# A change to a kernel

A Trainium2 kernel in Tile. Each change is traced through the code before it is run; then its result is given, and at the end why.

## The inputs

From the reference program:

~~~python
D_MODEL = 1024
BATCH = 1
SEQ = 512
DEPTH = 2
N_MIXERS = 2
N_CONV_LAYERS = (DEPTH + 1) // 2
N_MLA_LAYERS = DEPTH // 2
N_DENSE_LAYERS = (DEPTH + 1) // 2
N_MOE_LAYERS = DEPTH // 2
CONV_WIDTH = 3
N_HEADS = 8
QK_NOPE_DIM = 128
QK_ROPE_DIM = 64
QK_HEAD_DIM = QK_NOPE_DIM + QK_ROPE_DIM
V_HEAD_DIM = 128
Q_LORA_RANK = 384
KV_LORA_RANK = 256
ROPE_THETA = 10000.0
Q_BLOCK = 128
D_FF_DENSE = 2816
N_EXPERTS = 8
TOP_K = 2
D_FF_EXPERT = 2048
EPS = 1e-6
kernel_name = "hybrid_shortconv_mla_moe_trunk"
_drawn_inputs = setup_inputs
def setup_inputs(seed: int = 0) -> dict:
    key = jax.random.key(seed)
    ks = jax.random.split(key, 24)
    f32 = jnp.float32
    res_scale = (2 * DEPTH) ** -0.5
    def w(k, shape, fan_in, extra=1.0):
        return jax.random.normal(k, shape, f32) * (fan_in ** -0.5) * extra
    def gain(k, shape):
        return 1.0 + 0.02 * jax.random.normal(k, shape, f32)
    x = jax.random.normal(ks[0], (BATCH, SEQ, D_MODEL), f32)
    start = jax.random.randint(ks[1], (BATCH, 1), 0, 4096, dtype=jnp.int32)
    positions = (start + jnp.arange(SEQ, dtype=jnp.int32)[None, :]).astype(jnp.int32)
    return {
        "x": x,
        "positions": positions,
        "norm_mix": gain(ks[2], (DEPTH, D_MODEL)),
        "norm_ffn": gain(ks[3], (DEPTH, D_MODEL)),
        "conv_w_in": w(ks[4], (N_CONV_LAYERS, D_MODEL, 3 * D_MODEL), D_MODEL),
        "conv_w": w(ks[5], (N_CONV_LAYERS, CONV_WIDTH, D_MODEL), CONV_WIDTH),
        "conv_w_out": w(ks[6], (N_CONV_LAYERS, D_MODEL, D_MODEL), D_MODEL, res_scale),
        "mla_w_down": w(ks[7], (N_MLA_LAYERS, D_MODEL, Q_LORA_RANK + KV_LORA_RANK + QK_ROPE_DIM), D_MODEL),
        "mla_q_a_norm": gain(ks[8], (N_MLA_LAYERS, Q_LORA_RANK)),
        "mla_kv_a_norm": gain(ks[9], (N_MLA_LAYERS, KV_LORA_RANK)),
        "mla_w_uq": w(ks[10], (N_MLA_LAYERS, Q_LORA_RANK, N_HEADS * QK_HEAD_DIM), Q_LORA_RANK),
        "mla_w_ukv": w(ks[11], (N_MLA_LAYERS, KV_LORA_RANK, N_HEADS * (QK_NOPE_DIM + V_HEAD_DIM)), KV_LORA_RANK),
        "mla_q_norm": gain(ks[12], (N_MLA_LAYERS, QK_HEAD_DIM)),
        "mla_k_norm": gain(ks[13], (N_MLA_LAYERS, QK_HEAD_DIM)),
        "mla_w_o": w(ks[14], (N_MLA_LAYERS, N_HEADS * V_HEAD_DIM, D_MODEL), N_HEADS * V_HEAD_DIM, res_scale),
        "ffn_w_gate": w(ks[15], (N_DENSE_LAYERS, D_MODEL, D_FF_DENSE), D_MODEL),
        "ffn_w_up": w(ks[16], (N_DENSE_LAYERS, D_MODEL, D_FF_DENSE), D_MODEL),
        "ffn_w_down": w(ks[17], (N_DENSE_LAYERS, D_FF_DENSE, D_MODEL), D_FF_DENSE, res_scale),
        "moe_router": w(ks[18], (N_MOE_LAYERS, D_MODEL, N_EXPERTS), D_MODEL),
        "moe_w_gate": w(ks[19], (N_MOE_LAYERS, N_EXPERTS, D_MODEL, D_FF_EXPERT), D_MODEL),
        "moe_w_up": w(ks[20], (N_MOE_LAYERS, N_EXPERTS, D_MODEL, D_FF_EXPERT), D_MODEL),
        "moe_w_down": w(ks[21], (N_MOE_LAYERS, N_EXPERTS, D_FF_EXPERT, D_MODEL), D_FF_EXPERT, res_scale),
    }
def setup_inputs(seed=0):
    import zlib
    import numpy as np
    out = dict(_drawn_inputs(seed))
    spreads = {}
    factors = {'norm_ffn': 2.747,
     'mla_q_a_norm': 8.0,
     'mla_kv_a_norm': 7.525,
     'mla_q_norm': 8.0,
     'mla_k_norm': 8.0}
    for name, (base, spread) in spreads.items():
        noise = np.random.default_rng([zlib.crc32(name.encode()), seed]).standard_normal(out[name].shape)
        drawn = base * np.exp(spread * noise) if base else spread * noise
        out[name] = __import__('jax').numpy.asarray(drawn.astype(out[name].dtype))
    for name, factor in factors.items():
        out[name] = (out[name] * factor).astype(out[name].dtype)
    return out
~~~

## The kernel

This version passes the check below. Parts that the changes do not touch are left out, as marked.

~~~python
import math
from contextlib import ExitStack
from functools import partial
from itertools import chain
import concourse.bass as bass
import concourse.tile as tile
from concourse import mybir
from concourse.bass import ds
from concourse._compat import with_exitstack
F32 = mybir.dt.float32
F32R = mybir.dt.float32r
BF16 = mybir.dt.bfloat16
# ... lines 13 to 15 left out
AX = mybir.AxisListType
PSUM = bass.MemoryType.PSUM
DRAM = bass.MemoryType.DRAM
P = 128
T = 512
D = 1024
NB = D // P
TB = T // P
EPS = 1e-6
H = 8
NE = 8
CAP = 152
# ... lines 28 to 30 left out
CW = 2176
# ... lines 32 to 36 left out
V_QN = 61
V_KN = 62
NV = 63
class Stream:
    def __init__(self, nc, raw_pool, pool, chunks, ahead, raws):
# ... lines 42 to 45 left out
        self.raw, self.hi, self.lo = {}, {}, {}
# ... lines 47 to 64 left out
    def split_hi(self):
# ... lines 66 to 68 left out
        hi = self.pool.tile([P, wt], F32R, name="w_hi", tag="w_hi", bufs=self.ahead + 1)
        self.nc.scalar.copy(hi[:, :w], self.raw[k][:, :w])
        self.hi[k] = hi
        self.n_split += 1
    def split_lo(self):
# ... lines 74 to 76 left out
        lo = self.pool.tile([P, wt], lo_dt, name="w_lo", tag="w_lo", bufs=self.ahead + 1)
        self.nc.vector.tensor_tensor(lo[:, :w], self.raw.pop(k)[:, :w], self.hi[k][:, :w].bitcast(F32), ALU.subtract)
        self.lo[k] = lo
        self.n_lo += 1
    def split(self, parts=None):
# ... lines 82 to 86 left out
        raw = self.raw.pop(k)
        hi = self.hi[k] = self.pool.tile([P, CW], F32R, name="w_hi", tag="w_hi", bufs=self.ahead + 1)
        lo = self.lo[k] = self.pool.tile([P, CW], F32R, name="w_lo", tag="w_lo", bufs=self.ahead + 1)
# ... lines 90 to 92 left out
        for n in parts:
            s = slice(a, a + n)
            self.nc.scalar.copy(hi[:, s], raw[:, s])
            self.nc.vector.tensor_tensor(lo[:, s], raw[:, s], hi[:, s].bitcast(F32), ALU.subtract)
            a += n
            yield
    def chunk(self):
        self.k += 1
        if self.manual:
            return self.hi[self.k], self.lo[self.k]
        while self.n_split < min(self.k + self.ahead + 1, self.limit):
            while self.n_raw < min(self.n_split + self.raws, self.raw_limit):
                list(self.load())
            list(self.split())
        self.hi.pop(self.k - 1, None)
        self.lo.pop(self.k - 1, None)
        return self.hi[self.k], self.lo[self.k]
    def block(self):
# ... lines 111 to 115 left out
        return self.hi[self.k][:, s], self.lo[self.k][:, s]
# ... lines 117 to 122 left out
def hybrid_trunk_kernel(ctx, tc, xT_in, pos_in, vecs_in, rope_g, invf_in, ident_in, cst_in, info_in, dslot_in, gain_in,
# ... lines 124 to 127 left out
    tt = nc.vector.tensor_tensor
    ts = nc.vector.tensor_scalar
    stt = nc.vector.scalar_tensor_tensor
    cpool = ctx.enter_context(tc.tile_pool(name="cpool", bufs=1))
# ... lines 132 to 135 left out
    for n in ("h0", "h1", "h2", "o0", "h3", "o1", "o2", "o3"):
        i = int(n[1])
        chunks.append((w_hp[i], 2176, F32R) if n[0] == "h" else (w_o[i], 2048, F32R))
# ... lines 139 to 144 left out
    xT = right(ctx, "xtpool").tile([P, NB, T], F32, name="xT")
# ... lines 146 to 152 left out
    for kb in range(NB):
        next(first)
        if kb == 0:
            nc.sync.dma_start(vec, vecs_in)
        if kb == 5:
            next(first)
        nc.sync.dma_start(xT[:, kb, :], xT_in[:, kb, :])
    list(first)
# ... lines 161 to 174 left out
    def constants(pool):
# ... lines 176 to 190 left out
        tt(rt, rt, vec[:, V_FFN1:V_FFN1 + NB][:, :, None].to_broadcast([P, NB, NE]), ALU.mult)
# ... lines 192 to 206 left out
    def col(i):
        return vec[:, i:i + 1]
# ... lines 209 to 216 left out
    def rsqrt(out_t, m, tmp):
# ... lines 218 to 221 left out
        ts(tmp, tmp, -0.5, 1.5, op0=ALU.mult, op1=ALU.add)
# ... lines 223 to 229 left out
    def sumsq(acc, kb, src, pool):
        if kb == 0:
            act(acc, src, AF.Square)
        else:
            sq = pool.tile([P, T], F32, name="sq", tag="sq")
            act(sq, src, AF.Square)
            tt(acc, acc, sq, ALU.add)
    def split_x(xs, kb, g, pool):
        xh, xl, acc = xs
        act(xh[:, kb, :], xT[:, kb, :], AF.Copy, scale=col(g + kb))
        stt(xl[:, kb, :], xT[:, kb, :], col(g + kb), xh[:, kb, :].bitcast(F32), op0=ALU.mult, op1=ALU.subtract)
        sumsq(acc, kb, xT[:, kb, :], pool)
    def tok_sums(ps, acc):
        for tb in range(TB):
# ... lines 244 to 246 left out
    with tc.tile_pool(name="dn", bufs=1) as dn, tc.tile_pool(name="dt", bufs=2) as dt, \
            tc.tile_pool(name="dps", bufs=8, space=PSUM) as dps:
        def psum():
            return dps.tile([P, T], F32, name="ps", tag="ps")
        def norm_bcast(acc):
            ps = psum()
            mm(ps, ones, acc, start=True, stop=True)
            m = dt.tile([P, T], F32, name="t1")
            ts(m, ps, 1.0 / D, EPS, op0=ALU.mult, op1=ALU.add)
# ... lines 256 to 262 left out
        ps = psum()
# ... lines 264 to 266 left out
        rows0 = [psum() for _ in range(3)]
        first = chain(ws.split(parts[0]), ws.split(parts[1]))
        ws.manual = True
        for kb in range(NB):
            next(first)
            if kb == 5:
                next(first)
# ... lines 274 to 276 left out
        list(first)
# ... lines 278 to 284 left out
        for i in range(NB):
            pc, pu, pb = rows0 if i == 0 else [psum() for _ in range(3)]
            if i:
                row3(pc, NB, xs[0], xs[1])
                row3(pu, NB, xs[0], xs[1])
                row3(pb, NB, xs[0], xs[1])
            if i == 0:
                r = norm_bcast(xs[2])
                r2 = dn.tile([P, T], F32, name="r2")
                tt(r2, r, r, ALU.mult)
            c = dt.tile([P, T], F32, name="t1")
            tt(c, pc, r2, ALU.mult)
            vp = vpad[i % 2]
            tt(vp[:, 2:], pu, c, ALU.mult)
            y = dt.tile([P, T], F32, name="t2")
            act(y, vp[:, 0:T], AF.Copy, scale=col(V_CONV + i))
            stt(y, vp[:, 1:T + 1], col(V_CONV + 8 + i), y, op0=ALU.mult, op1=ALU.add)
            stt(y, vp[:, 2:T + 2], col(V_CONV + 16 + i), y, op0=ALU.mult, op1=ALU.add)
            b = dt.tile([P, T], F32, name="t1")
            tt(b, pb, r, ALU.mult)
            tt(y, y, b, ALU.mult)
            nc.scalar.copy(gh[:, i, :], y)
            tt(gl[:, i, :], y, gh[:, i, :].bitcast(F32), ALU.subtract)
            if i == 1:
                tables = rope_tables(tc, rope_pool, dt, pos_in, invf_in, rope_g)
                constants(dt)
        xs = new_xs()
        for fo in range(NB):
            ps = psum()
            row3(ps, NB, gh, gl)
            tt(xT[:, fo, :], ps, xT[:, fo, :], ALU.add)
            split_x(xs, fo, V_FFN0, dt)
        for half in range(2):
            ah = dn.tile([P, 11, T], F32R, name="ah")
            al = dn.tile([P, 11, T], F32R, name="al")
            for f in range(11):
                pg, pu = psum(), psum()
                row3(pg, NB, xs[0], xs[1])
                row3(pu, NB, xs[0], xs[1])
                if half == 0 and f == 0:
                    r = norm_bcast(xs[2])
                g = dt.tile([P, T], F32, name="t1")
                tt(g, pg, r, ALU.mult)
                act(g, g, AF.Silu)
                u = dt.tile([P, T], F32, name="t2")
                tt(u, pu, r, ALU.mult)
                tt(u, u, g, ALU.mult)
                nc.scalar.copy(ah[:, f, :], u)
                tt(al[:, f, :], u, ah[:, f, :].bitcast(F32), ALU.subtract)
            if half == 1:
                xs = new_xs()
            for fo in range(NB):
                ps = psum()
                row3(ps, 11, ah, al)
                tt(xT[:, fo, :], ps, xT[:, fo, :], ALU.add)
                if half == 1:
                    split_x(xs, fo, V_MIX1, dt)
    man = ExitStack()
    man.enter_context(tc.manual_schedule())
    ws.manual = True
    list(ws.load())
    mctx = ExitStack()
    mp = mctx.enter_context(tc.tile_pool(name="mp", bufs=1))
    mps = mctx.enter_context(tc.tile_pool(name="mps", bufs=8, space=PSUM))
    mt = mctx.enter_context(tc.tile_pool(name="mt", bufs=2))
    m1ctx = ExitStack()
    m1 = m1ctx.enter_context(tc.tile_pool(name="m1", bufs=1))
    def psum():
        return mps.tile([P, T], F32, name="ps", tag="ps")
    def small(shape, name, bufs=2):
        return spool.tile([P] + shape, F32, name=name, tag=f"s_{name}", bufs=bufs)
    def bc(ap, shape):
        return ap[:, :, None].to_broadcast(shape)
    def split_ps(hi, lo, ps, g=None):
        if g is None:
            nc.scalar.copy(hi, ps)
            tt(lo, ps, hi.bitcast(F32), ALU.subtract)
        else:
            act(hi, ps, AF.Copy, scale=g)
            stt(lo, ps, g, hi.bitcast(F32), op0=ALU.mult, op1=ALU.subtract)
# ... lines 365 to 379 stand in the diff
    m = cpool.tile([P, 12], F32, name="m12")
    rs = cpool.tile([P, 12], F32, name="rs12")
    r1sq = cpool.tile([P, 4], F32, name="r1sq")
    ssr = cpool.tile([P, 4], F32, name="ssr")
    sc2 = cpool.tile([P, 8], F32, name="sc2")
    r1, s_cq, s_ckv = rs[:, 0:4], rs[:, 4:8], rs[:, 8:12]
    def down_mm():
# ... lines 387 to 392 stand in the diff
        if i in (0, 3):
            act(acc_kv if i else acc_q, ps, AF.Square)
        else:
            acc = acc_q if i < 3 else acc_kv
            sq = mt.tile([P, T], F32, name="sq", tag="p", bufs=3)
            act(sq, ps, AF.Square)
            tt(acc, acc, sq, ALU.add)
        stt(cl[:, i, :], ps, col(g), ch[:, i, :].bitcast(F32), op0=ALU.mult, op1=ALU.subtract)
    def token_scale(c, acc, n):
        ps = psum()
        tok_sums(ps[:, 0:4], acc)
        mc = m[:, c:c + 4]
        if c:
            tt(mc, ps[:, 0:4], r1sq, ALU.mult)
            ts(mc, mc, 1.0 / n, EPS, op0=ALU.mult, op1=ALU.add)
        else:
            ts(mc, ps[:, 0:4], 1.0 / n, EPS, op0=ALU.mult, op1=ALU.add)
        rsqrt_s(rs[:, c:c + 4], mc)
        if c:
            tt(rs[:, c:c + 4], rs[:, c:c + 4], r1, ALU.mult)
        else:
            tt(r1sq, r1, r1, ALU.mult)
    def rope(dst, src, nh, which):
        t = [tables[:, which, i, :, None, :].to_broadcast([P, TB, nh, 32]) for i in range(4)]
        a = mt.tile([P, TB, nh, 32], F32, name="ra", tag=f"ra{nh}", bufs=1)
        b = mt.tile([P, TB, nh, 32], F32, name="rb2", tag=f"rb{nh}", bufs=1)
        x1, x2 = src[:, :, :, 0:32], src[:, :, :, 32:64]
        tt(a, x1, t[0], ALU.mult)
        tt(b, x2, t[1], ALU.mult)
        tt(dst[:, :, :, 0:32], a, b, ALU.subtract)
        tt(a, x2, t[2], ALU.mult)
        tt(b, x1, t[3], ALU.mult)
        tt(dst[:, :, :, 32:64], a, b, ALU.add)
    b8 = [P, TB, 2]
    class Pair:
        def __init__(s, hp):
            s.hp = hp
            s.n_h, s.n_o = (0, 1, 2, 4)[hp], (3, 5, 6, 7)[hp]
            s.qT, s.kT = {}, {}
        def begin(s):
            s.q_sb = mp.tile([P, TB, 2, 192], F32, name="q_sb")
            s.k_sb = mp.tile([P, TB, 2, P], F32, name="k_sb")
            s.v = [mt.tile([P, TB, 2, P], F32R, name=n) for n in ("vh", "vl")]
            s.ssq, s.ssk = small([TB, 2], "ssq"), small([TB, 2], "ssk")
        def arenas(s):
# ... lines 438 to 462 stand in the diff
            ps = psum()[:, 0:384]
            for kc in range(3):
                w_s = slice(kc * 384, (kc + 1) * 384)
# ... lines 466 to 471 stand in the diff
                act(junk, ps[:, h * 192:(h + 1) * 192], AF.Square, accum_out=s.ssq[:, tb, h:h + 1])
        def k_scales(s):
            s_k, a_k = small([TB, 2], "s_k"), small([TB, 2], "a_k")
            ssk = s.ssk
            tt(ssk, ssk, bc(sc2[:, 4:8], b8), ALU.mult)
            tt(ssk, ssk, bc(ssr, b8), ALU.add)
# ... lines 478 to 491 stand in the diff
        def q_scales(s):
# ... lines 493 to 518 stand in the diff
            rp = slice(64 * h, 64 * h + 64)
            ps = psum()
            i = 0
            for a, b in ((0, 0), (0, 1), (1, 0)):
                mm(ps[:, 0:n], s.qT[h][a][:, q_s], s.kT[h][b][:, 0:n], start=i == 0, stop=False)
                i += 1
# ... lines 525 to 537 stand in the diff
            ts(s.p[:, 0:n], s.p[:, 0:n], s.rsum, None, op0=ALU.mult)
            return s.p
        def probs(s, qb, p):
            if qb == 0:
                s.pt = [mp.tile([P, TB, T], F32R, name=n) for n in ("pth", "ptl")]
            n = (qb + 1) * P
            q_s = slice(qb * P, n)
# ... lines 545 to 552 stand in the diff
            for kb in range(TB):
                k_s = slice(kb * P, T)
# ... lines 555 to 561 stand in the diff
                b_s = slice((2 * fo + h) * P, (2 * fo + h + 1) * P)
                mm(ps, wh[:, b_s], s.o[0][:, h, :], start=h == 0, stop=False)
                mm(ps, wh[:, b_s], s.o[1][:, h, :], start=False, stop=False)
                mm(ps, wl[:, b_s], s.o[0][:, h, :], start=False, stop=h == 1)
# ... lines 566 to 634 stand in the diff
        def put(i, *fs):
            f[i].extend(fs)
        kv, q = [[partial(g, tb) for tb in range(TB)] for g in (nxt.kv, nxt.q)] if nxt else (None, None)
        o = [partial(prv.out_row, fo) for fo in range(NB)] if prv else None
# ... lines 639 to 651 stand in the diff
            put(0, nxt.begin, kv[0], kv[1])
            put(1, kv[2], kv[3], q[0])
            put(2, q[1], nxt.k_scales, q[2], o[0])
            put(3, q[3], o[1], nxt.q_rope, o[2])
            put(4, nxt.tr_kr, nxt.q_scales, partial(nxt.tr_k, 0), o[3])
            put(5, partial(nxt.tr_q, 0), nxt.tr_qr, o[4])
            put(6, o[5], o[6])
            put(7, o[7])
        else:
            put(2, o[0])
            put(3, o[1], o[2])
# ... lines 663 to 699 stand in the diff
    mraw = ctx.enter_context(tc.tile_pool(name="mraw", bufs=1, reuse_waits="tile"))
    wmoe = ctx.enter_context(tc.tile_pool(name="wmoe", bufs=1, reuse_waits="tile"))
    fp = ctx.enter_context(tc.tile_pool(name="fp", bufs=2, reuse_waits="tile"))
    octx, pctx = ExitStack(), ExitStack()
    ot = octx.enter_context(tc.tile_pool(name="ot", bufs=2, reuse_waits="tile"))
    ips = ctx.enter_context(tc.tile_pool(name="ips", bufs=1, space=PSUM, reuse_waits="tile"))
    lps = pctx.enter_context(tc.tile_pool(name="lps", bufs=1, space=PSUM, reuse_waits="tile"))
    ops = pctx.enter_context(tc.tile_pool(name="ops", bufs=5, space=PSUM, reuse_waits="tile"))
    plt = lps.tile([P, T], F32, name="plt")
    misc = lps.tile([P, T], F32, name="misc")
    pl = misc[:, 0:64].rearrange("p (t k e) -> p t k e", t=TB, k=2)
    pss = misc[:, 64:64 + TB]
    pc = misc[:, 72:112].rearrange("p (t e) -> p t e", e=NE)
    ws.k, ws.raw_pool, ws.raws, ws.raw_limit = n_dense - 1, mraw, 5, len(chunks)
    ws.raw_0, ws.raws2 = n_dense, 1
    for _ in range(5):
        list(ws.load())
    split = {}
    def logits(fo):
        xh, xl = split.pop(fo)
        mm(plt[0:2 * NE, :], rhl[:, fo, :], xh, start=fo == 0, stop=False)
        mm(plt[0:NE, :], rhl[:, fo, 0:NE], xl, start=False, stop=fo == NB - 1)
    for fo in range(NB):
        ps = ops.tile([P, T], F32, name="ps", tag="ps")
        pairs[3].out_mm(ps, fo)
        if fo >= 2:
            logits(fo - 2)
        tt(xT[:, fo, :], ps, xT[:, fo, :], ALU.add)
        xh = ot.tile([P, T], F32R, name="xhr", bufs=3)
        xl = ot.tile([P, T], F32R, name="xlr", bufs=3)
        nc.scalar.copy(xh, xT[:, fo, :])
        if fo > 0:
            pxh, pxl = split[fo - 1]
            tt(pxl, xT[:, fo - 1, :], pxh.bitcast(F32), ALU.subtract)
        split[fo] = xh, xl
        sq = acc if fo == 0 else ot.tile([P, T], F32, name="sq", tag="sq")
        act(sq, xT[:, fo, :], AF.Square)
        if 0 < fo < NB - 1:
            nc.gpsimd.tensor_tensor(acc, acc, sq, ALU.add)
    tt(xl, xT[:, NB - 1, :], xh.bitcast(F32), ALU.subtract)
    tr = [[None, quarter(part, 1)] for part in "hl"]
    hps = []
    def rows_mm(i):
        hf, tb = divmod(i, TB)
        ps = ops.tile([P, T], F32, name="ps", tag="ps")
        hps.append(ps)
        for j in range(4):
            nc.tensor.transpose(ps[:, j * P:(j + 1) * P], xT[:, hf * 4 + j, tb * P:(tb + 1) * P], ident)
    def rows_ev(i):
        hf, tb = divmod(i, TB)
        hi, lo = tr[0][hf][:, tb, :], tr[1][hf][:, tb, :]
        act(hi, hps[i], AF.Copy, scale=r3[:, tb:tb + 1])
        stt(lo, hps[i], r3[:, tb:tb + 1], hi.bitcast(F32), op0=ALU.mult, op1=ALU.subtract)
    for i in range(4):
        rows_mm(i)
    logits(NB - 2)
    logits(NB - 1)
    rows_mm(4)
    lgt = ot.tile([2 * NE, T], F32, name="lgt", bufs=1)
    nc.scalar.copy(lgt, plt[0:2 * NE, :])
    tt(acc, acc, sq, ALU.add)
    for tb in range(TB):
        nc.tensor.transpose(misc[:, tb * 2 * NE:(tb + 1) * 2 * NE], lgt[:, tb * P:(tb + 1) * P],
                            ident[0:2 * NE, 0:2 * NE])
    for tb in range(TB):
        t_s = slice(tb * P, (tb + 1) * P)
        mm(pss[:, tb:tb + 1], acc[:, t_s], ones[:, 0:1], start=tb == 0, stop=tb == TB - 1)
    octx.close()
    wctx.close()
    gctx = ExitStack()
    gpool = right(gctx, "gpool")
    gain = gpool.tile([P, D], F32, name="gain")
    nc.gpsimd.dma_start(gain, gain_in)
    class Expert:
        def __init__(s, block_row, slot):
            s.block_row, s.slot = block_row, slot
        def select(s, e, eng):
            s.oh = fp.tile([P, TB, CAP], BF16, name="oh", bufs=1)
            for tb in range(TB):
                eng.tensor_scalar(s.oh[:, tb, :], iota, pos[:, tb, e:e + 1], None, op0=ALU.is_equal)
# ... lines 780 to 787 left out
        def place(s, pv):
            idf = fp.tile([HC, 2, 2], F32, name="idf", bufs=2)
            s.ids = fp.tile([HC, 2, 2], I32, name="ids", bufs=2)
            nc.vector.tensor_reduce(idf[:, :, 0], pv[:, 0, :, 0:2], axis=AX.X, op=ALU.add)
            tt(idf[:, :, 1], pv[:, 0, :, 2], dslot, ALU.mult)
            tt(idf[:, :, 1], idf[:, :, 0], idf[:, :, 1], ALU.subtract)
            tt(idf[:, :, 1], idf[:, :, 1], dslot, ALU.add)
            nc.vector.tensor_copy(s.ids, idf)
            s.src = lambda hf: s.ids[:, hf, 0:1]
            s.dst = lambda hf: s.ids[:, hf, 1:2]
            s.gate = fp.tile([HC, 2], F32, name="gate", bufs=3)
            nc.vector.tensor_reduce(s.gate, pv[:, 1, :, 0:3], axis=AX.X, op=ALU.add)
            s.gate_ap = lambda hf: s.gate[:, hf:hf + 1]
        def gather(s):
            s.xr = late[0].tile([HC, 2, D], F32, name="xr")
            for hf in range(2):
                nc.gpsimd.indirect_dma_start(
                    out=s.xr[:, hf, :], out_offset=None, in_=hrow,
                    in_offset=bass.IndirectOffsetOnAxis(ap=s.src(hf), axis=0))
        def hold(s):
            s.xe, s.xb = xe2[:, :, s.slot], xb2[:, :, s.slot]
        def load_mm(s, g):
# ... lines 810 to 813 left out
            s.pv = ps[:, 0:(f1 - f0) * CAP].rearrange("p (f s) -> p f s", s=CAP)
            for f in range(f0, f1):
                for hf in range(2):
                    nc.tensor.transpose(s.pv[:, f - f0, hf * HC:(hf + 1) * HC],
                                        s.xr[:, hf, f * P:(f + 1) * P], ident[0:HC, 0:HC])
        def load_ev(s, g):
            f0, f1 = ((0, 3), (3, 6), (6, 8))[g]
            nc.scalar.copy(s.xe[:, f0:f1, 0, :], s.pv)
            nc.scalar.copy(s.xb[:, f0:f1, :], s.pv)
            tt(s.xe[:, f0:f1, 1, :], s.pv, s.xe[:, f0:f1, 0, :].bitcast(F32), ALU.subtract)
        def row(s, ps, hl, n, x2, xb, flip, late=()):
            order = [k for k in range(n) if k not in late]
            for kcs in (order, list(late)):
# ... lines 827 to 842 left out
        def hidden_add(s):
            s.p2 = ep2.tile([P, 2, CAP], F32, name="p2")
            nc.scalar.copy(s.p2, s.ps[:, :, CAP:2 * CAP])
            tt(s.p2, s.ps[:, :, 0:CAP], s.p2, ALU.add)
# ... lines 847 to 854 left out
        def down_mm(s, fo, flip):
            if fo == 0:
                s.y = late[0].tile([P, NB, CAP], F32, name="y")
            if fo % 2 == 0:
                s.ps = gps.tile([P, 2, T], F32, name="gu", tag="gu")
            s.row([s.ps[:, fo % 2]], [s.block_row(NF)], NF, s.ae, s.ab, flip, (NF - 1,) if fo == 0 else ())
        def down_add(s, fo):
            p2 = ep2.tile([P, 2, CAP], F32, name="p2")
            nc.scalar.copy(p2, s.ps[:, :, CAP:2 * CAP])
            tt(s.y[:, fo - 1:fo + 1, :], s.ps[:, :, 0:CAP], p2, ALU.add)
# ... lines 865 to 871 left out
        def store_ev(s, g):
            hf, q = divmod(g, 2)
            act(s.yt[:, hf, q * T:(q + 1) * T], s.tp[0:HC, :], AF.Copy, scale=s.gate_ap(hf))
            if q == 1:
                nc.gpsimd.indirect_dma_start(
                    out=out, out_offset=bass.IndirectOffsetOnAxis(ap=s.dst(hf), axis=0),
                    in_=s.yt[:, hf, :], in_offset=None, compute_op=ALU.add)
# ... lines 879 to 882 left out
    list(ws.load())
# ... lines 884 to 905 left out
    nc.vector.tensor_reduce(lg, pl.rearrange("p t k e -> p t e k"), axis=AX.X, op=ALU.add)
    a = lg[:, :, None, :].to_broadcast(sh4)
    b = lg[:, :, :, None].to_broadcast(sh4)
# ... lines 909 to 913 left out
    tt(eq, eq, low[:, None, :, :].to_broadcast(sh4), ALU.mult)
    ts(m4, pss, 1.0 / D, EPS, op0=ALU.mult, op1=ALU.add)
    rsqrt_s(r3, m4)
    tt(cmp, cmp, eq, ALU.add)
    rank = cpool.tile(sh3, F32, name="rank")
    nc.vector.tensor_reduce(rank, cmp, axis=AX.X, op=ALU.add)
    ts(sel_b, rank, 2.0, None, op0=ALU.is_lt)
    mm(pc, tri, sel, start=True, stop=False)
    for tb in range(TB):
        mm(pc[:, tb + 1:, :], ones_b, sel[:, tb:tb + 1, :].to_broadcast([P, TB - tb, NE]), start=False, stop=tb == TB - 1)
    mx = ot1([P, TB], "mx4")
    nc.vector.tensor_reduce(mx, lg, axis=AX.X, op=ALU.max)
    pos = cpool.tile(sh3, F32, name="pos")
    stt(pos, pc[:, 0:TB, :], 1.0, sel_b, op0=ALU.add, op1=ALU.mult)
# ... lines 928 to 931 left out
    for tb in range(TB):
# ... lines 933 to 943 left out
    for f in range(NB):
        ps = ops.tile([P, T], F32, name="ps", tag="ps")
        pv = ps[:, 0:2 * CAP].rearrange("p (e s) -> p e s", e=2)
        for part in range(2):
            for tb in range(TB):
                mm(pv, tr[part][f // 4][:, tb, (f % 4) * P:(f % 4 + 1) * P], oh2[:, tb],
                   start=part == 0 and tb == 0, stop=part == 1 and tb == TB - 1)
        g = col(V_FFN1 + f)
        act(xe2[:, f, :, 0, :], pv, AF.Copy, scale=g)
        act(xb2[:, f], pv, AF.Copy, scale=g)
        stt(xe2[:, f, :, 1, :], pv, g, xe2[:, f, :, 0, :].bitcast(F32), op0=ALU.mult, op1=ALU.subtract)
# ... lines 955 to 958 left out
    tt(lg, lg, bc(mx, sh3), ALU.subtract)
    tt(lg, lg, bc(r3, sh3), ALU.mult)
    act(lg, lg, AF.Exp)
# ... lines 962 to 964 left out
    nc.vector.tensor_reduce(gs, gts, axis=AX.X, op=ALU.add)
# ... lines 966 to 979 left out
    def base_mm(g):
        tb, hf = divmod(g, 2)
        base[g] = tps.tile([P, T], F32, name="tp", tag="tp")
        for i in range(4):
            nc.tensor.transpose(base[g][:, i * P:(i + 1) * P], xT[:, hf * 4 + i, tb * P:(tb + 1) * P], ident)
    def base_ev(g):
        tb, hf = divmod(g, 2)
# ... lines 987 to 989 left out
    def hrow_piece(tb):
        hs = gpool.tile([P, D], F32, name="hs")
        for hf in range(2):
            h = hs[:, hf * T:(hf + 1) * T]
            hi, lo = [t[hf][:, tb, :].bitcast(F32) for t in tr]
            nc.gpsimd.tensor_tensor(h, hi, lo, ALU.add)
# ... lines 996 to 998 left out
    for e in range(NE):
        x, nxt, prv = ex[e], ex[e + 1] if e + 1 < NE else None, ex[e - 1] if e else None
        for c in range(24):
            k = 24 * e + c
            storing = prv and 1 <= c <= 4
            loading = nxt and e > 0 and c in (17, 19, 21)
# ... lines 1005 to 1007 left out
            if loading:
                nxt.load_mm((c - 17) // 2)
# ... lines 1010 to 1019 left out
            else:
                x.down_mm(c - NF, 0)
# ... lines 1022 to 1025 left out
            if loading:
                nxt.load_ev((c - 17) // 2)
# ... lines 1028 to 1033 left out
            if ws.n_raw <= last_k:
                list(ws.load())
            if c < NF - 1:
                x.hidden_gate()
            if e == 0:
                if c == 2:
                    x.find(0)
                    nxt.select(1, nc.gpsimd)
                if c in (2, 4, 6, 8):
                    hrow_piece(c // 2 - 1)
                if c == 9:
                    nxt.find(1)
                if c == 12:
                    gctx.close()
                    xctx.close()
                    late.append(right(ctx, "late"))
            elif nxt and c == 3:
                nxt.select(e + 1, nc.gpsimd)
            elif nxt and c == 6:
                nxt.find(e + 1)
                nxt.gather()
# ... lines 1055 to 1057 left out
    ts(nx[:, 0:NE], cnt, float(CAP), None, op0=ALU.is_gt)
    for i in range(2, -(-T // CAP)):
        ts(nx2, cnt, float(i * CAP), None, op0=ALU.is_gt)
        tt(nx[:, 0:NE], nx[:, 0:NE], nx2, ALU.add)
    nc.vector.tensor_reduce(nx[:, NE:], nx[:, 0:NE], axis=AX.X, op=ALU.max)
# ... lines 1063 to 1069 left out
    with tc.For_i(0, any_extra, 3):
# ... lines 1071 to 1077 left out
        tt(slot, pos, ebase[:, None, :].to_broadcast(sh3), ALU.add)
        idxf = ep.tile([P, TB, 2], F32, name="idxf", bufs=1)
        for k in range(2):
            w = ep.tile(sh3, F32, name="selk", bufs=1)
            stt(w, rank, float(k), slot, op0=ALU.is_equal, op1=ALU.mult)
            nc.vector.tensor_reduce(idxf[:, :, k], w, axis=AX.X, op=ALU.add)
        idx = ep.tile([P, TB, 2], I32, name="idx", bufs=1)
        nc.vector.tensor_copy(idx, idxf)
        for tb in range(TB):
            for k in range(2):
                nc.gpsimd.indirect_dma_start(
                    out=tab, out_offset=bass.IndirectOffsetOnAxis(ap=idx[:, tb, k:k + 1], axis=0),
                    in_=pay[:, tb, :], in_offset=None)
        with tc.For_i(0, NE, 1) as e:
            n_chunk = nc.values_load(extra[0:1, ds(e, 1)], min_val=0, max_val=3)
            with tc.For_i(0, n_chunk, 1) as i:
# ... lines 1094 to 1102 left out
                x.src, x.dst = (lambda hf: tx[:, hf, 0:1]), (lambda hf: tx[:, hf, 1:2])
# ... lines 1104 to 1113 left out
                for fo in range(NB):
                    x.down_mm(fo, 0)
                    if fo % 2:
                        x.down_add(fo)
# ... lines 1118 to 1120 left out
def rope_tables(tc, cpool, mt, pos_in, invf_in, rope_g):
    nc = tc.nc
    act = nc.scalar.activation
    tt = nc.vector.tensor_tensor
    ts = nc.vector.tensor_scalar
# ... lines 1126 to 1137 left out
    tt(ang, posf[:, :, None].to_broadcast(sh), invf[:, None, :].to_broadcast(sh), ALU.mult)
    magic = 1.5 * 2.0 ** 23
    ts(k, ang, 1.0 / (2.0 * math.pi), magic, op0=ALU.mult, op1=ALU.add)
    ts(k, k, -magic, None, op0=ALU.add)
    rest = 2.0 * math.pi
    for i in range(6):
# ... lines 1144 to 1146 left out
        stt(ang, k, -piece, ang, op0=ALU.mult, op1=ALU.add)
    lim = 3.1415925
    ts(ang, ang, lim, -lim, op0=ALU.min, op1=ALU.max)
# ... lines 1150 to 1152 left out
    act(cos, ang, AF.Sin, scale=0.5)
    tt(cos, cos, cos, ALU.mult)
    ts(cos, cos, -2.0, 1.0, op0=ALU.mult, op1=ALU.add)
    tab = cpool.tile([P, 2, 4, TB, 32], F32, name="ropetab")
    for w in range(2):
        g1 = rg[:, w * 64:w * 64 + 32][:, None, :].to_broadcast(sh)
        g2 = rg[:, w * 64 + 32:w * 64 + 64][:, None, :].to_broadcast(sh)
# ... lines 1160 to 1164 left out
def _host(inp):
# ... lines 1166 to 1177 left out
    xT = np.ascontiguousarray(x.T.reshape(NB, P, T).transpose(1, 0, 2))
# ... lines 1179 to 1194 left out
    for h in range(2):
        s = slice(11 * h, 11 * h + 11)
        ff.append(np.stack([g[s], u[s]], 1).reshape(-1, P, P))
        ff.append(d[:, s].reshape(-1, P, P))
# ... lines 1199 to 1228 left out
    return dict(xT_in=xT, pos_in=pos, vecs_in=vecs, rope_g=rope_g, invf_in=invf, ident_in=ident, cst_in=cst, info_in=info, dslot_in=dslot, gain_in=gain,
# ... lines 1230 to 1246 left out
~~~

## The check

Each version is built for the chip and then run in the instruction-level simulator with its race detector on. The run must end, and the outputs must be finite and agree with the reference within bounds. A version can fail by a data race, a semaphore race, a deadlock, NaN or inf, wrong values, a read of memory that it has not written, or a refusal by the build. The simulator fills memory that was never written with NaN and refuses most reads of bytes that still belong to an earlier tile. Tile gives a tile its slot at its first write; tiles of one tag take their slots in the order in which the code first writes them, while other ready work may be reordered; a deadlock over slots is found when the kernel is built.

## Change 1, to the kernel above

~~~diff
--- before.py
+++ after.py
@@ -365,15 +365,23 @@
     def split_next(n=4):
         g = ws.split([ws.chunks[ws.n_split][1] // n] * n)
         def step(i):
-            next(g)
-            if i == n - 1:
+            if i < n:
+                next(g)
+            else:
                 list(g)
                 if ws.n_raw < ws.raw_limit:
                     list(ws.load())
-        return [partial(step, i) for i in range(n)]
-    def run(fs):
+        return [partial(step, i) for i in range(n + 1)]
+    pending = []
+    def flush():
+        while pending:
+            pending.pop(0)()
+    def run(*fs):
         for f in fs:
-            f()
+            ev = f()
+            flush()
+            if ev:
+                pending.append(ev)
     ch = mp.tile([P, 5, T], F32R, name="ch")
     cl = mp.tile([P, 5, T], F32R, name="cl")
     acc_q = m1.tile([P, T], F32, name="acc_q")
@@ -387,6 +395,9 @@
         ps = psum()
         row3(ps, NB, xs[0], xs[1])
         return ps
+    def down(i):
+        ps = down_mm()
+        return lambda: down_ev(i, ps)
     def down_ev(i, ps):
         g = V_QA + i
         act(ch[:, i, :], ps, AF.Copy, scale=col(g))
@@ -438,25 +449,23 @@
             s.o = [t[:, 2 * (s.hp % 2):2 * (s.hp % 2) + 2, :] for t in o_ar]
             s.qr = [t[:, s.hp % 2, :] for t in qk_ar]
             s.kr = [t[:, 2 + s.hp % 2, :] for t in qk_ar]
-        def kv_mm(s, tb):
+        def kv(s, tb):
             wh, wl = ws.hi[NA + s.n_h], ws.lo[NA + s.n_h]
             t_s = slice(tb * P, (tb + 1) * P)
-            ps = s.ps = psum()
+            ps = psum()
             for kc in range(2):
                 w_s = slice(1152 + kc * 512, 1152 + (kc + 1) * 512)
                 mm(ps, ch[:, 3 + kc, t_s], wh[:, w_s], start=kc == 0, stop=False)
                 mm(ps, ch[:, 3 + kc, t_s], wl[:, w_s], start=False, stop=False)
                 mm(ps, cl[:, 3 + kc, t_s], wh[:, w_s], start=False, stop=kc == 1)
-        def kv_ev(s, tb):
-            pv = s.ps.rearrange("p (h k d) -> p h k d", h=2, k=2)
+            return lambda: s.kv_ev(tb, ps)
+        def kv_ev(s, tb, ps):
+            pv = ps.rearrange("p (h k d) -> p h k d", h=2, k=2)
             nc.scalar.copy(s.k_sb[:, tb], pv[:, :, 0, :])
             for h in range(2):
                 junk = mt.tile([P, 192], F32, name="junk", bufs=1)
                 act(junk[:, 0:P], pv[:, h, 0, :], AF.Square, accum_out=s.ssk[:, tb, h:h + 1])
             split_ps(s.v[0][:, tb], s.v[1][:, tb], pv[:, :, 1, :], s_ckv[:, tb:tb + 1])
-        def kv(s, tb):
-            s.kv_mm(tb)
-            s.kv_ev(tb)
         def q(s, tb):
             wh, wl = ws.hi[NA + s.n_h], ws.lo[NA + s.n_h]
             t_s = slice(tb * P, (tb + 1) * P)
@@ -466,6 +475,8 @@
                 mm(ps, ch[:, kc, t_s], wh[:, w_s], start=kc == 0, stop=False)
                 mm(ps, ch[:, kc, t_s], wl[:, w_s], start=False, stop=False)
                 mm(ps, cl[:, kc, t_s], wh[:, w_s], start=False, stop=kc == 2)
+            return lambda: s.q_ev(tb, ps)
+        def q_ev(s, tb, ps):
             nc.scalar.copy(s.q_sb[:, tb], ps.rearrange("p (h d) -> p h d", h=2))
             for h in range(2):
                 junk = mt.tile([P, 192], F32, name="junk", bufs=1)
@@ -478,14 +489,14 @@
             ts(ssk, ssk, 1.0 / 192, EPS, op0=ALU.mult, op1=ALU.add)
             rsqrt_s(s_k, ssk)
             nc.gpsimd.tensor_tensor(a_k, s_k, bc(s_ckv, b8), ALU.mult)
+            for h in range(2):
+                nc.gpsimd.tensor_tensor(s.k_sb[:, :, h, :], s.k_sb[:, :, h, :],
+                                        a_k[:, :, h:h + 1].to_broadcast([P, TB, P]), ALU.mult)
             nc.gpsimd.tensor_tensor(s_k, s_k, bc(r1, b8), ALU.mult)
             s.krh = mp.tile([P, TB, 2, 64], F32, name="krh")
             for h in range(2):
                 nc.gpsimd.tensor_tensor(s.krh[:, :, h, :], kr[:, :, 0, :],
                                         s_k[:, :, h:h + 1].to_broadcast([P, TB, 64]), ALU.mult)
-            for h in range(2):
-                nc.gpsimd.tensor_tensor(s.k_sb[:, :, h, :], s.k_sb[:, :, h, :],
-                                        a_k[:, :, h:h + 1].to_broadcast([P, TB, P]), ALU.mult)
         def q_rope(s):
             s.qro = mp.tile([P, TB, 2, 64], F32, name="qro")
             rope(s.qro, s.q_sb[:, :, :, 128:192], 2, 0)
@@ -493,26 +504,25 @@
             s_q = small([TB, 2], "s_q")
             ssq = s.ssq
             tt(ssq, ssq, bc(sc2[:, 0:4], b8), ALU.mult)
-            ts(ssq, ssq, 1.0 / 192, EPS, op0=ALU.mult, op1=ALU.add)
+            ts(ssq, ssq, 192 * EPS, None, op0=ALU.add)
             rsqrt_s(s_q, ssq)
             nc.gpsimd.tensor_tensor(s_q, s_q, bc(s_cq, b8), ALU.mult)
-            ts(s_q, s_q, 192.0 ** -0.5, None, op0=ALU.mult)
             s.s_q = s_q
         def transposed(s, dst, src, g=None):
             ps = psum()
             for tb in range(TB):
                 nc.tensor.transpose(ps[:, tb * P:(tb + 1) * P], src(tb), ident)
-            split_ps(dst[0], dst[1], ps, g)
+            return lambda: split_ps(dst[0], dst[1], ps, g)
         def tr_kr(s):
-            s.transposed(s.kr, lambda tb: s.krh[:, tb])
+            return s.transposed(s.kr, lambda tb: s.krh[:, tb])
         def tr_qr(s):
-            s.transposed(s.qr, lambda tb: s.qro[:, tb])
+            return s.transposed(s.qr, lambda tb: s.qro[:, tb])
         def tr_k(s, h):
             s.kT[h] = [mt.tile([P, T], F32R, name=n) for n in ("kTh", "kTl")]
-            s.transposed(s.kT[h], lambda tb: s.k_sb[:, tb, h, :], col(V_KN))
+            return s.transposed(s.kT[h], lambda tb: s.k_sb[:, tb, h, :], col(V_KN))
         def tr_q(s, h):
             s.qT[h] = [mt.tile([P, T], F32R, name=n) for n in ("qTh", "qTl")]
-            s.transposed(s.qT[h], lambda tb: s.q_sb[:, tb, h, 0:P], col(V_QN))
+            return s.transposed(s.qT[h], lambda tb: s.q_sb[:, tb, h, 0:P], col(V_QN))
         def scores(s, h, qb):
             n = (qb + 1) * P
             q_s = slice(qb * P, n)
@@ -525,13 +535,16 @@
             for a, b in ((0, 0), (0, 1), (1, 0)):
                 mm(ps[:, 0:n], s.qr[a][rp, q_s], s.kr[b][rp, 0:n], start=False, stop=False)
             mm(ps[:, q_s], ident_b, mask_b, start=False, stop=True)
+            return lambda: s.softmax(h, qb, ps[:, 0:n])
+        def softmax(s, h, qb, ps):
+            n = (qb + 1) * P
             mx = small([1], "mx", 4)
-            nc.vector.tensor_reduce(mx, ps[:, 0:n], axis=AX.X, op=ALU.max)
+            nc.vector.tensor_reduce(mx, ps, axis=AX.X, op=ALU.max)
             sq_ap = s.s_q[:, qb, h:h + 1]
             ts(mx, mx, sq_ap, -1.0, op0=ALU.mult, op1=ALU.mult)
             p = s.p = mt.tile([P, T], F32, name="p", bufs=3)
             s.rsum = small([1], "rsum", 4)
-            act(p[:, 0:n], ps[:, 0:n], AF.Exp, bias=mx, scale=sq_ap, accum_out=s.rsum)
+            act(p[:, 0:n], ps, AF.Exp, bias=mx, scale=sq_ap, accum_out=s.rsum)
         def scale(s, qb):
             n = (qb + 1) * P
             nc.vector.reciprocal(s.rsum, s.rsum)
@@ -545,8 +558,8 @@
             pt = psum()
             for kb in range(qb + 1):
                 nc.tensor.transpose(pt[:, kb * P:(kb + 1) * P], p[:, kb * P:(kb + 1) * P], ident)
-            split_ps(s.pt[0][:, 0:qb + 1, q_s], s.pt[1][:, 0:qb + 1, q_s],
-                     pt[:, 0:n].rearrange("p (k q) -> p k q", q=P))
+            hi, lo = [t[:, 0:qb + 1, q_s] for t in s.pt]
+            return lambda: split_ps(hi, lo, pt[:, 0:n].rearrange("p (k q) -> p k q", q=P))
         def values(s, h):
             ps = psum()
             vh, vl = s.v
@@ -555,7 +568,7 @@
                 mm(ps[:, k_s], vh[:, kb, h, :], s.pt[0][:, kb, k_s], start=kb == 0, stop=False)
                 mm(ps[:, k_s], vh[:, kb, h, :], s.pt[1][:, kb, k_s], start=False, stop=False)
                 mm(ps[:, k_s], vl[:, kb, h, :], s.pt[0][:, kb, k_s], start=False, stop=kb == TB - 1)
-            split_ps(s.o[0][:, h, :], s.o[1][:, h, :], ps)
+            return lambda: split_ps(s.o[0][:, h, :], s.o[1][:, h, :], ps)
         def out_mm(s, ps, fo):
             wh, wl = ws.hi[NA + s.n_o], ws.lo[NA + s.n_o]
             for h in range(2):
@@ -566,69 +579,51 @@
         def out_row(s, fo):
             ps = psum()
             s.out_mm(ps, fo)
-            tt(xT[:, fo, :], ps, xT[:, fo, :], ALU.add)
+            return lambda: tt(xT[:, fo, :], ps, xT[:, fo, :], ALU.add)
     pairs = [Pair(hp) for hp in range(4)]
     p0, p1 = pairs[0:2]
-    run(split_next())
+    run(*split_next())
     ps = down_mm()
     kr_raw = mt.tile([P, T], F32, name="kr_raw", tag="p", bufs=3)
     nc.scalar.copy(kr_raw, ps)
-    ps = down_mm()
+    ev = down(3)
     token_scale(0, xs[2], D)
     acc_kv = xpool.tile([P, T], F32, name="acc")
     pst = psum()
     kr_t = m1.tile([P, TB, 64], F32, name="kr_t")
     for tb in range(TB):
         nc.tensor.transpose(pst[:, tb * 64:(tb + 1) * 64], kr_raw[0:64, tb * P:(tb + 1) * P], ident[0:64, 0:64])
-    down_ev(3, ps)
+    ev()
     nc.vector.tensor_copy(kr_t, pst[:, 0:256].rearrange("p (t d) -> p t d", t=TB))
-    run(split_next())
-    ps = down_mm()
+    run(*split_next())
+    ev = down(4)
     kr = mp.tile([P, TB, 1, 64], F32, name="kr")
     rope(kr, kr_t[:, :, None, :], 1, 1)
     for tb in range(TB):
         junk = mt.tile([P, 192], F32, name="junk", bufs=1)
         act(junk[:, 0:64], kr_t[:, tb, :], AF.Square, accum_out=ssr[:, tb:tb + 1])
     tt(ssr, ssr, r1sq, ALU.mult)
-    down_ev(4, ps)
-    ps = down_mm()
+    ev()
+    ev = down(0)
     token_scale(8, acc_kv, 256)
     tt(sc2[:, 4:8], s_ckv, s_ckv, ALU.mult)
-    down_ev(0, ps)
-    run(split_next())
+    ev()
+    run(*split_next())
     p0.begin()
-    ps = down_mm()
-    down_ev(1, ps)
-    p0.kv(0)
-    p0.kv(1)
-    ps = down_mm()
-    down_ev(2, ps)
-    p0.kv(2)
-    p0.kv(3)
-    p0.k_scales()
+    run(partial(down, 1), partial(p0.kv, 0), partial(p0.kv, 1), partial(down, 2), partial(p0.kv, 2), partial(p0.kv, 3))
+    flush()
+    token_scale(4, acc_q, 384)
+    tt(sc2[:, 0:4], s_cq, s_cq, ALU.mult)
     o_ar = [quarter(part, 0) for part in "hl"]
     qk_ar = [quarter(part, 1) for part in "hl"]
     for p in pairs:
         p.arenas()
     w = split_next()
-    for tb in range(TB):
-        p0.q(tb)
-        if tb == 0:
-            token_scale(4, acc_q, 384)
-            tt(sc2[:, 0:4], s_cq, s_cq, ALU.mult)
-        w[tb]()
+    run(p0.k_scales, partial(p0.q, 0), w[0], partial(p0.q, 1), w[1], partial(p0.q, 2), w[2], partial(p0.tr_k, 0), w[3],
+        partial(p0.q, 3), w[4], partial(p0.tr_k, 1), p0.tr_kr)
     m1ctx.close()
-    p0.tr_kr()
-    p0.tr_k(0)
-    p0.tr_k(1)
-    p0.q_rope()
-    p0.tr_q(0)
-    p0.q_scales()
     p1.begin()
-    p1.kv(0)
-    p0.tr_qr()
-    p1.kv(1)
-    p0.tr_q(1)
+    run(partial(p0.tr_q, 0), p0.q_rope, partial(p1.kv, 0), p0.q_scales, partial(p1.kv, 1), partial(p0.tr_q, 1), p0.tr_qr)
     def fills(hp):
         cur, nxt, prv = pairs[hp], pairs[hp + 1] if hp < 3 else None, pairs[hp - 1] if hp else None
         f = [[] for _ in range(8)]
@@ -639,13 +634,12 @@
         if hp:
             put(0, partial(cur.tr_k, 1), partial(cur.tr_q, 1))
         if hp == 0:
-            w = split_next()
             put(0, kv[2], kv[3])
-            put(1, q[0], w[0], nxt.k_scales)
-            put(2, q[1], w[1])
-            put(3, q[2], w[2], w[3])
-            put(4, q[3], nxt.q_rope, nxt.tr_kr)
-            put(5, nxt.q_scales, partial(nxt.tr_k, 0))
+            put(1, q[0], nxt.k_scales)
+            put(2, q[1])
+            put(3, q[2])
+            put(4, q[3], nxt.q_rope, partial(nxt.tr_k, 0))
+            put(5, nxt.q_scales, nxt.tr_kr)
             put(6, partial(nxt.tr_q, 0))
             put(7, nxt.tr_qr)
         elif nxt:
@@ -663,37 +657,43 @@
             put(4, o[3])
             put(5, o[4])
             put(6, o[5])
-            put(7, o[6])
         return f
-    split_at = {(0, 4): 2, (0, 5): 2, (1, 4): 2, (1, 5): 2, (2, 0): 2, (2, 1): 2,
-                (2, 4): 2, (2, 5): 2, (3, 0): 2, (3, 1): 2}
-    held, todo = None, []
+    def weights(hp, i):
+        if hp == 0:
+            return [4, 5] if i == 0 else []
+        return []
+    split_at = {(0, 1): 1, (0, 2): 2, (0, 3): 2, (0, 5): 2, (0, 6): 2, (0, 7): 1, (1, 4): 2, (1, 5): 2, (1, 6): 1,
+                (2, 0): 2, (2, 1): 3, (2, 4): 2, (2, 5): 2, (2, 6): 1, (3, 0): 2, (3, 1): 3}
+    last, todo = None, []
     for j in range(4 * 8):
         hp, i = divmod(j, 8)
         h, qb = divmod(i, 4)
         pr = pairs[hp]
         if i == 0:
             f = fills(hp)
-        pr.scores(h, qb)
-        if j > 4 and qb == 1:
-            done[0].values(done[1])
-        fs = list(f[i])
-        if fs:
-            fs.pop(0)()
-        p = pr.scale(qb)
-        if held:
-            held()
-        held = partial(pr.probs, qb, p)
+        ev = pr.scores(h, qb)
+        flush()
+        if last:
+            p = last[0].scale(last[1])
+        pending.append(ev)
+        flush()
+        fs = f[i]
+        if qb == 1 and j > 4:
+            run(partial(done[0].values, done[1]))
+        run(*fs[:1])
+        if last:
+            run(partial(last[0].probs, last[1], p))
+        last = pr, qb
         if qb == 3:
             done = pr, h
         for n in range(split_at.get((hp, i), 0)):
             if not todo:
                 todo = split_next()
             todo.pop(0)()
-        run(fs)
-    held()
-    pairs[2].out_row(7)
-    pairs[3].values(1)
+        run(*fs[1:])
+    run(partial(pairs[2].out_row, 6), partial(pr.probs, 3, pr.scale(3)), partial(pairs[2].out_row, 7))
+    run(partial(pr.values, 1))
+    flush()
     acc = xpool.tile([P, T], F32, name="acc")
     mctx.close()
     rctx.close()
~~~

### Trace

1. The hunks, in the diff's order.
 - `split_next` returns n+1 steps, the last doing `list(g)` and the raw load. `run` takes `*fs`, keeps a `pending` list and runs `flush()` after each `f()`.
 - `down(i)` returns a deferred `down_ev`.
 - `kv` and `q` return deferred evacuations, with `ps` captured.
 - `k_scales` multiplies `k_sb` before it makes `krh`.
 - `q_scales` folds 192 ** -0.5 into the epsilon.
 - `transposed`, `tr_*`, `scores`, `probs`, `values` and `out_row` return their evacuations as lambdas.
 - The prologue is reordered. `fills(0)` loses its weight steps, `split_at` is retimed, and the main loop is rewritten. A new `weights` function is never called.

2. Weight splits. Could the five-step generators fall out of phase? Eight hp chunks come as h0,h1,h2,o0,h3,o1,o2,o3. The third `run(*split_next())` makes h0 and `w[0]`..`w[4]` makes h1. `split_at` then gives 1+2+2=5 (h2), 2+2+1=5 (o0), 2+2+1=5 (h3), 2+3=5 (o1), 5 (o2), 5 (o3). `todo` empties exactly at each chunk's end. First uses: h2 at hp 1 i 0, o0 at hp 1 i 2, h3 at hp 2 i 0, o1 at hp 2 i 2, o2 at hp 3, o3 at the final rows. Each follows its split.

3. The slots of `w_hi`: `ahead` is not printed, so take the tightest case, two. o0 replaces h1 at (0,5), and h1 is last read by `q[3]` at i=4. h3 replaces h2 at (1,4), last read at i=3. o1 replaces o0 at (2,0), whose last row is at hp 1 i 7. o2 replaces h3 at (2,4), last read at i=3. o3 replaces o1 at (3,0), whose last row is at hp 2 i 7. No cycle appears.

4. `q_scales` arithmetic. The old form was rsqrt(x/192+EPS)·192^-0.5. The new form is rsqrt(x+192·EPS), which equals rsqrt(192·(x/192+EPS)), the same number. The body of `rsqrt_s` is left out, so its range is not judged.

5. `k_scales`: `a_k` is made from `s_k` before `s_k` is multiplied by `r1`, and the `k_sb` multiplies read only `a_k`. The reorder keeps the values. It is called after a `flush()` that emits `kv_ev(3)`, so `ssk` is complete.

6. First prologue run: `down(1), kv(0), kv(1), down(2), kv(2), kv(3)`, then `flush()`. `kv` reads `ch[:, 3]` and `ch[:, 4]`, whose `ev()` calls came earlier. `token_scale(4, acc_q, 384)` follows the flush, so all three squares are in `acc_q`.

7. Second run: `k_scales, q(0), w[0], q(1), w[1], q(2), w[2], tr_k(0), w[3], q(3), w[4], tr_k(1), tr_kr`. `q(0)` reads `ch[:, 0:3]`, complete. At its end the evacuation of `tr_kr` is pending. It reads PSUM and writes `s.kr` (index 2 of `qk_ar`), so closing `m1ctx` does not touch it.

8. Third run: `tr_q(0), q_rope, p1.kv(0), q_scales, p1.kv(1), tr_q(1), tr_qr`. The first `f()` is followed by the flush that emits the `tr_kr` split. `q_rope` reads `q_sb`, whose `q_ev(3)` was flushed after `w[4]`. At the last two entries, `tr_q(1)` transposes, the flush emits the `kv(1)` evacuation, and the split of `tr_q(1)` is appended. Then `tr_qr` transposes, the flush emits the `tr_q(1)` split, and `pending.append(ev)` stores the split of `tr_qr`. `run` returns with one entry in `pending`: `split_ps(dst[0], dst[1], ps, g)` with `dst` = `s.qr`.

9. Is that entry emitted before `s.qr` is read? After the run come `def fills`, `def weights`, `split_at` and `last, todo = None, []`. None of them calls `flush()`. At j=0, `f = fills(hp)` builds lists of partials only. The next line is `ev = pr.scores(h, qb)`, and `flush()` stands on the line after it.

10. Inside `scores(0, 0)`: n=128, q_s=0:128, rp=0:64. The call issues `mm(ps[:, 0:n], s.qr[a][rp, q_s], s.kr[b][rp, 0:n], ...)` three times, reading both `s.qr[0]` and `s.qr[1]`. Their only writer for pair 0 is the pending split. Tile takes dependencies from the order in which the code traces accesses, so the matmul is the earlier access and the split becomes a write after read. Nothing can move the write ahead of the matmul.

11. Was anything else put in those bytes? `s.qr` is `t[:, s.hp % 2, :]` of `qk_ar`, made by `quarter(part, 1)` just before. `tr_kr` writes index 2 for pair 0, so the arena tile has its slot by then. Index 0 has no writer, since no earlier pair exists. The body of `quarter` is left out. If it returns a fresh tile, the bytes at index 0 are unwritten under this tile or belong to its predecessor. If it returned a view of a longer-lived array, the read would give stale finite numbers.

12. Does the same gap recur at later pair boundaries? At hp 0, i=7, `nxt.tr_qr` is `fs[:1]`, and the following `run(partial(last[0].probs, ...))` flushes its split before j=8. Pairs 2 and 3 have `tr_qr` at i=5. The gap is only at j=0. `qT[0]` and `kT[0]` are complete there.

13. `scale` and `softmax` state: at j, `last[0].scale(last[1])` reads `s.p` and `s.rsum` before the appended `softmax` replaces them. The returned `p` goes to `probs`. This matches the old pairing.

14. `values` against `pt`: at j=5 the matmuls of `values(0)` come before `probs(0)` of head 1 allocates new `pth`/`ptl`. At j=9, `values(1)` of pair 0 comes after the split of its last `probs`, flushed during j=8.

15. PSUM and `vh` at hp 1: the `kv(0)` evacuation at j=8 writes a third `vh` in two slots, so it waits for pair 0's `values(1)` at j=9. PE tiles from `scores` at j=8 are scores, tr_k, probs, tr_q, kv, kv, scores, values: eight tiles for eight slots. The tile before them is evacuated earlier. PE reaches `values` without the blocked ACT work, so this is no cycle.

16. Tail: `out_row` 6, then `probs(3)`, then `out_row` 7, whose `run` flushes the `probs` split. `values(1)` is traced after it, and the final `flush()` precedes `mctx.close()`. This is in order.

17. Weighing. Slots, weight phases, scale algebra and tail hold on the printed lines. The missing flush between the third prologue run and `pr.scores` at j=0 is certain on every schedule, because it is fixed in traced order. The first score matmuls should read the rope half of pair 0's queries before it exists. The expected first failure is the simulator's refusal of that read. NaN or wrong values are lesser possibilities that hang on the unseen `quarter`.

Verdict before the run: it reads memory that it has not written, or goes out of bounds (chance of passing: 3 in 100).

### Result

The version read memory that it had not written, or went out of bounds.

~~~text
RuntimeError: Attempt to read data for sbuf tensor xh1_3772 (id: 351) accessed memory that's potentially conflicting with
  - xh1_3066 (line 225, id: 278)
~~~

## Trying a fix

Steps 8 to 11 found this fault. `xh1_3772` is likely the high tile of `qk_ar`, and `xh1_3066`, made at line 225, the earlier owner of its bytes. The repair must trace the pending `s.qr` split before `pr.scores` at j=0. Step 12 finds no other gap.

~~~diff
--- before.py
+++ after.py
@@ -625,4 +625,5 @@
     p1.begin()
     run(partial(p0.tr_q, 0), p0.q_rope, partial(p1.kv, 0), p0.q_scales, partial(p1.kv, 1), partial(p0.tr_q, 1), p0.tr_qr)
+    flush()
     def fills(hp):
         cur, nxt, prv = pairs[hp], pairs[hp + 1] if hp < 3 else None, pairs[hp - 1] if hp else None
~~~

The added `flush()` emits both writes of `s.qr` before the first scores, so those matmuls depend on them. It adds no tile and no PSUM slot, and later iterations keep their deferred order. The `flush()` at j=0 then finds an empty list. The remaining risk is a second fault that the early stop hid, in the retimed splits or slot reuse with left-out bodies. The printed order of both looks sound, so a pass is likely. Chance of passing: 88 in 100.

The patched version passed the check.

The run confirms that the missing flush was the whole fault under this check; it does not prove `quarter`'s left-out body, on which the tile's naming rested, and the patched version was not run on a chip. The patch cures the fault. It gives up only the delay of this one split past the first scores. Placing `p0.tr_qr` before `partial(p0.tr_q, 1)` should also serve, since `s.qT[1]` is first read at j=4; that order was not run.

## Why change 1 failed

Tile takes dependencies in traced order, so a deferred write protects only readers traced after it; the check refuses most reads of an earlier tile's bytes, these matmuls' among them. Before the change, `transposed` called `split_ps` at once, so `p0.tr_qr()` had traced its writes before any scores. A chip would be harmed too: the matmuls would use leftover data for pair 0, head 0, query block 0 (not run).

The trace in hindsight. The trace's forecast of the failure was right. Steps 8 to 10 decided it, and they hold. The recount agrees: five steps per chunk, eight PSUM tiles from the j=8 scores to the j=9 `values`, and the gap only at j=0.

Step 11 left open what `quarter` returns; the message shows that the bytes read were still an earlier tile's. Step 3 rested on an assumed two slots, since `ahead` is not printed, and step 4 left the body of `rsqrt_s` unjudged. The patched version keeps those lines and passes, which supports both conclusions but does not show the assumed count of slots. No second fault showed.

To carry over. When evacuations become deferred lambdas drained by a flush, list what is still pending as each batch returns and check that a flush precedes the first reader of its destination, especially between a prologue and the first loop trip.
